# A change to a kernel

A Trainium2 kernel in raw Bass. Each change is traced through the code before it is run; then its result is given, and at the end why.

## The inputs

From the reference program:

~~~python
D_MODEL = 1024
BATCH = 1
SEQ = 512
DEPTH = 2
A_HEAD_DIM = 64
A_Q_HEADS = 8
A_KV_HEADS = 2
WINDOW = 128
ROPE_THETA = 10000.0
B_HEADS = 4
B_HEAD_DIM = 128
B_CONV = 4
B_CHUNK = 64
LRU_WIDTH = D_MODEL
LRU_BLOCKS = 4
LRU_CONV = 4
LRU_C = 8.0
D_FF = 4 * D_MODEL
A_Q_W = A_Q_HEADS * A_HEAD_DIM
A_KV_W = A_KV_HEADS * A_HEAD_DIM
B_W = B_HEADS * B_HEAD_DIM
HYB_SPLITS = (A_Q_W, A_KV_W, A_KV_W, 3 * B_W, B_W, B_HEADS, B_HEADS)
HYB_PROJ = A_Q_W + 2 * A_KV_W + 4 * B_W + 2 * B_HEADS
MIX_W = A_Q_W + B_W
N_HYB = (DEPTH + 1) // 2
N_REC = DEPTH // 2
DN_ALPHA = (2 * DEPTH) ** 0.25
DN_BETA = (8 * DEPTH) ** -0.25
LN_EPS = 1e-5
NORM_EPS = 1e-6
HEAD_DIM = 64
A_GROUPS = ((128, 1), (512, 4), (2048, 16))
A_HEADS_PER_GROUP = 4
A_HEADS = A_HEADS_PER_GROUP * len(A_GROUPS)
A_WIDTH = A_HEADS * HEAD_DIM
B_HEADS_2 = D_MODEL // HEAD_DIM
B_WIDTH = B_HEADS_2 * HEAD_DIM
N_A = DEPTH // 2
N_B = DEPTH - N_A
D_FF_2 = 2816
CONV_W = 3
ROPE_DIM = HEAD_DIM // 4
BLK = 128
def setup_inputs(seed=0):
    out = dict(first_inputs(seed))
    for name, value in second_inputs(seed + 1).items():
        if name != "x":
            out[name + "_2"] = value
    return out
def setup_inputs(seed=0):
    import zlib
    import numpy as np
    out = dict(_drawn_inputs(seed))
    spreads = {}
    factors = {'hyb_sinks': 26.336,
     'hyb_a_log': 3.104,
     'hyb_norm_w': 23.337,
     'rec_b_a': 51.386,
     'rec_b_x': 8.0,
     'conv_b_2': 4.932}
    for name, (base, spread) in spreads.items():
        noise = np.random.default_rng([zlib.crc32(name.encode()), seed]).standard_normal(out[name].shape)
        drawn = base * np.exp(spread * noise) if base else spread * noise
        out[name] = __import__('jax').numpy.asarray(drawn.astype(out[name].dtype))
    for name, factor in factors.items():
        out[name] = (out[name] * factor).astype(out[name].dtype)
    return out
~~~

## The kernel

This version passes the check below. Parts that the changes do not touch are left out, as marked.

~~~python
import numpy as np
import concourse.bass as bass
from concourse import mybir
from contextlib import ExitStack
from itertools import chain
F = mybir.dt.float32
R = mybir.dt.float32r
B16 = mybir.dt.bfloat16
ACT = mybir.ActivationFunctionType
ALU = mybir.AluOpType
AXX = mybir.AxisListType.X
T = 512
# ... lines 13 to 20 left out
VEC_AT = {}
_n = 0
for _name, _k in VEC_SIZES:
# ... lines 24 to 30 stand in the diff
    at, out = 0, {}
    for name, k in parts:
        out[name] = (at, k)
# ... lines 34 to 40 left out
def plan_units():
    plan = [("hyb", i, 8) for i in range(23)] + [("hwo", i, 8) for i in range(8)]
    def mlp(l):
        out = []
        for what, q in MLP_PARTS:
# ... lines 46 to 49 left out
        for what, q in FFN_PARTS:
# ... lines 51 to 70 left out
    def at(self, key, by=1):
        self.n += by
        self.value[key] = self.n
        return self.sem, by
    def at_all(self, keys):
        self.n += len(keys)
        for key in keys:
            self.value[key] = self.n
        return self.sem, len(keys)
class Lane:
    def __init__(self, e):
        self.e, self.met = e, {}
    def wait_ge(self, signal, key):
        if self.e is COUNT:
            return
        value = signal.value[key]
        if self.met.get(signal, 0) < value:
            self.met[signal] = value
            self.e.wait_ge(signal.sem, value)
class Count:
    def then_inc(self, sem, by):
        return self
    def op(self, *args, **kw):
# ... lines 94 to 100 stand in the diff
        def sb(name, shape, dt=F):
            return ctx.enter_context(nc.sbuf_tensor(name, shape, dt))
        signals = []
        def signal(name):
            signals.append(Signal(ctx.enter_context(nc.semaphore("s_" + name))))
# ... lines 106 to 115 left out
        TM = sb("TM", [128, 8, T])
# ... lines 117 to 119 left out
        CST = sb("CST", [128, len(SMALL) * 128])
        COL = sb("COL", [128, 256])
        identb = sb("IDB", [128, 128], B16)[:, :]
        causal = sb("CSL", [128, 128], B16)[:, :]
        VEC = sb("VEC", [128, NVEC])
        PS = [ctx.enter_context(nc.psum_tensor(f"ps{i}", [128, T], F)) for i in range(8)]
        cst = {n: CST[:, 128 * i:128 * i + 128] for i, n in enumerate(SMALL)}
        ident, ones, onesd = cst["ident"], cst["ones"], cst["onesd"]
        EPS5, EPS6 = COL[:, 254:255], COL[:, 255:256]
        S1, S2, RS = TM[:, 0, :], TM[:, 1, :], TM[:, 2, :]
# ... lines 130 to 134 left out
        def vec(name, i=0, n=1, lo=0, hi=128):
            a = VEC_AT[name] + i
            return VEC[lo:hi, a:a + n]
        def c_of(base, at, name, lo=0, hi=128):
            a, k = at[name]
            return base[lo:hi, a:a + k]
        def c0(name, lo=0, hi=128):
            return c_of(Yf, at0, name, lo, hi)
        def c2(name, lo=0, hi=128):
            return c_of(ARf[:, 18 * T:], at2, name, lo, hi)
# ... lines 145 to 155 left out
        for u, (name, at, kb) in enumerate(PLAN):
            UNIT.setdefault(name, []).append(u)
# ... lines 158 to 177 left out
        def split_for(split, lane, us, i, beside=0):
# ... lines 179 to 181 left out
        def split_last(split, lane, us, m, beside, last=True):
# ... lines 183 to 186 left out
        def claim(pe, b):
            for taken, key in pe.until.pop(b, []):
                pe.wait_ge(taken, key)
# ... lines 190 to 195 left out
        def unit(pe, u, b, xh, xl, ready, fill=None):
# ... lines 197 to 219 left out
        def unit_tok(pe, us, banks, ready, strided, fill=None):
            n = len(us)
            slots, w = sorted(u % NW for u in us), 128 * n
            slots = slice(slots[0], slots[-1] + 1, max(slots[-1] - slots[0], 1))
            for b in banks:
                claim(pe, b)
            for u in us:
                pe.wait_ge(w_lo, u)
            for t in range(4):
                c = w * (t % (4 // n))
                out = PS[banks[t * n // 4]][:, c:c + w]
                for k in range(8):
                    tk = slice(t, T, 4) if strided else slice(128 * t, 128 * t + 128)
                    wh = WH[:, slots, 128 * k:128 * k + 128]
                    wl = WL[:, slots, 128 * k:128 * k + 128]
                    pe.wait_ge(*ready[k])
                    pe.e.matmul(out, XH[:, k, tk], wh, start=k == 0, stop=False)
                    pe.e.matmul(out, XL[:, k, tk], wh, start=False, stop=False)
                    mm = pe.e.matmul(out, XH[:, k, tk], wl, start=False, stop=k == 7)
                    if t == 3 and k == 7:
                        mm.then_inc(*unit_done.at_all(us))
                    if fill and k % 2:
                        fill(4 * t + k // 2)
# ... lines 243 to 252 left out
        gate_act, gate_dve, gate_pool = signal("gate_act"), signal("gate_dve"), signal("gate_pool")
        cv_act, cv_dve = signal("cv_act"), signal("cv_dve")
        rp_in, rp_rot, rp_sin, rp_cos, rp_out = [signal("rp_" + n) for n in ("in", "rot", "sin", "cos", "out")]
# ... lines 256 to 262 left out
        def tables(act):
            act.e.preload_act_table_set("natural_log_exp_and_others")
# ... lines 265 to 300 left out
        def stat_act(act, n, m, v, y, ready):
# ... lines 302 to 310 left out
            act.e.activation(TM[:, 6 + m % 2, c], y[:, c], ACT.Square).then_inc(*st_sq.at((n, m, v)))
        def stat_dve(dve, n, m, v, y, mean):
# ... lines 313 to 315 left out
            if m:
# ... lines 317 to 319 left out
                dve.e.tensor_tensor(S2[:, c], S2[:, c], TM[:, 6 + m % 2, c], ALU.add).then_inc(*st_s2.at((n, m, v)))
# ... lines 321 to 336 left out
        def mean_pe(pe, n, v):
# ... lines 338 to 340 left out
            pe.e.matmul(PS[b][:, h], onesd, S1[:, h], start=True, stop=True).then_inc(*st_sum.at((n, v, 1)))
            pe.until[b] = [(ln_c, (n, 7, v))]
        def stats_pe(pe, n, v, mean):
# ... lines 344 to 346 left out
            pe.e.matmul(PS[b][:, h], onesd, S2[:, h], start=True, stop=True).then_inc(*st_sum.at((n, v, 2)))
# ... lines 348 to 385 left out
        def center_dve(dve, n, i, v):
# ... lines 387 to 390 left out
            dve.e.tensor_tensor(TM[:, 3 + i % 3, h], X[:, i, h], PS[b][:, h], ALU.subtract).then_inc(*ln_c.at((n, i, v)))
# ... lines 392 to 431 left out
        def squares_act(act, key):
            for m in range(8):
# ... lines 434 to 437 left out
                act.e.activation(TM[:, 6 + m % 2, :] if m else S1, X[:, m, :], ACT.Square).then_inc(*rs_sq.at((key, m)))
        def squares_dve(dve, key):
            for m in range(1, 8):
# ... lines 441 to 443 left out
                dve.e.tensor_tensor(S1, S1, TM[:, 6 + m % 2, :], ALU.add).then_inc(*rs_sum.at((key, m)))
        def squares_pe(pe, key):
            claim(pe, 4)
            pe.wait_ge(rs_sum, (key, 7))
            pe.e.matmul(PS[4][:, :], onesd, S1, start=True, stop=True).then_inc(*sq_sum.at(key))
# ... lines 449 to 470 left out
        def rms_add_pool(pool, n):
            for v in range(2):
                h = HALF[v]
                for i in ON_POOL[n]:
                    pool.wait_ge(ln_c, (n, "y", i, v))
                    pool.e.tensor_tensor(X[:, i, h], X[:, i, h], TM[:, 3 + i % 3, h], ALU.add).then_inc(*ln_p.at((n, "add", i, v)))
# ... lines 477 to 575 left out
        def start_sp(sp):
            xin = D["x"].rearrange("(k p) t -> p k t", p=128)
            for m in range(8):
                sp.e.dma_start(X[:, m:m + 1, :], xin[:, m:m + 1, :]).then_inc(*x_in[m].at(0, 16))
                if m == 0:
                    sp.e.dma_start(RAW[:, 0, 0:512], D["hyb"][0, :, 0:512]).then_inc(*raw_first.at(0, 16))
                    sp.e.dma_start(RAW[:, 0, 512:1024], D["hyb"][0, :, 512:1024]).then_inc(*raw[0].at(0, 16))
# ... lines 583 to 586 left out
        def start_pool(pool):
            pool.wait_ge(x_in[1], 0)
            pool.e.dma_start(VEC[:, :], D["vec"]).then_inc(*c_vec.at(0, 16))
            pool.e.dma_start(CST[:, :], D["small"]).then_inc(*c_cst.at(0, 16))
            pool.wait_ge(x_in[7], 0)
            pool.e.dma_start(Yf[:, 0:n0], D["c0"]).then_inc(*c_c0.at(0, 16))
        def start_act(act):
            for m in range(8):
                act.wait_ge(x_in[m], 0)
                act.e.activation(XH[:, m, :], X[:, m, :], ACT.Copy).then_inc(*x_hi.at(("hyb", m)))
# ... lines 597 to 606 left out
            act.e.activation(causal, cst["causal"], ACT.Copy).then_inc(*const_b.at(0))
        def start_dve(dve):
            dve.e.memset(EPS5, 1e-5)
            dve.e.memset(EPS6, 1e-6).then_inc(*eps_set.at(0))
            for m in range(8):
                dve.wait_ge(x_hi, ("hyb", m))
                dve.e.tensor_tensor(XL[:, m, :], X[:, m, :], f32(XH[:, m, :]), ALU.subtract).then_inc(*x_lo.at(("hyb", m)))
# ... lines 614 to 621 left out
        def conv_act(act, key, dst, ps, w, taps, first, u):
            act.wait_ge(unit_done, u)
            act.e.activation(dst, ps, ACT.Identity, bias=first, scale=w(taps - 1)).then_inc(*cv_act.at(key))
        def conv_dve(dve, key, dst, ps, w, taps):
            dve.wait_ge(cv_act, key)
            for j in range(taps - 2, -1, -1):
# ... lines 628 to 630 left out
                dve.e.scalar_tensor_tensor(dst[:, s:T], ps[:, 0:T - s], w(j), dst[:, s:T],
                                           ALU.mult, ALU.add).then_inc(*cv_dve.at((key, j)))
        def softplus_act(act, own, out, x, tmp, ready):
            u, w, l, d = tmp
# ... lines 635 to 646 left out
        def softplus_dve(dve, own, out, x, tmp):
            u, w, l, d = tmp
# ... lines 649 to 670 left out
            dve.wait_ge(gate_dve, (own, "l/d"))
            dve.e.tensor_tensor(l, l, u, ALU.mult).then_inc(*gate_dve.at((own, "log1p")))
            yield
# ... lines 674 to 696 stand in the diff
        OUT_BANKS = {"hwo": (4, 5, 6, 7), "rwo": (0, 1, 2, 4), "woa": (4, 5, 6, 7), "wob": (2, 4, 5, 7)}
        def mixed(key):
            return lambda m, v: (x_mix, (key, *earlier(m, v)))
# ... lines 700 to 722 left out
        def mix_out_act(act, name, n, first=True):
            if first:
                tables(act)
# ... lines 726 to 749 left out
        def mlp_act(act, l):
            w1, w2 = UNIT[f"w1_{l}"], UNIT[f"w2_{l}"]
            for what, q in MLP_PARTS:
                o = 16 * (q % 2)
                for m in range(8):
                    if what == "up":
                        u, p = w1[8 * q + m], 8 * q + m - 2
                        split_for(split_hi, act, w1, 8 * q + m, 3)
                        r, h = TM[:, 2 + m % 2, :], TM[:, 4 + m % 2, :]
# ... lines 759 to 883 left out
        def ffn_dve(dve, l, n, take):
            up = UNIT[f"up_{l}"]
            def taps(q, m, s):
                _, blk, pair = ffn_at(q, m, s)
                dst, u = pair[s], TM[:, 6 + s, :]
# ... lines 889 to 903 left out
            for what, q in FFN_PARTS:
                if what == "up":
                    for m in range(PARTS[q]):
                        for s in range(2):
# ... lines 908 to 916 left out
                            dve.e.tensor_tensor(TM[:, 6 + s, :], PS[b][:, :], RS, ALU.mult).then_inc(*f_u.at((l, q, m, s)))
# ... lines 918 to 1023 left out
        QKV, Z, QA = [sl(i) for i in range(12)], [sl(12 + i) for i in range(4)], [sl(16 + i) for i in range(4)]
        KA, VA, GR, BR = sl(20), sl(21), sl(22), sl(23)
        GROW = [sl(24 + i)[32:36, :] for i in range(5)]
        CH = [slice(128 * c, 128 * c + 128) for c in range(4)]
        QKA = QA + [KA]
# ... lines 1029 to 1036 left out
        def hybrid_in_pe(pe):
            us, ready = UNIT["hyb"], ready_of("hyb")
            claim(pe, 0)
            claim(pe, 1)
# ... lines 1041 to 1054 left out
            pe.until[1] = [(cv_dve, (("hyb", 0), 0))]
            for i in range(1, 12):
                b = (i + 1) % 4
                unit_or_done(pe, us[i + 1], b, i + 1 < 2, ready)
                pe.until[b] = [(cv_dve, (("hyb", i), 0))]
            pe.wait_ge(c_cst, 0)
            def norm(m):
                b = 4 + m % 2
                claim(pe, b)
                pe.wait_ge(nm_sq, m)
                pe.e.matmul(PS[b][:, :], ones, TM[:, 2 + m % 2, :], start=True, stop=True).then_inc(*nm_sum.at(m))
# ... lines 1066 to 1072 left out
            def columns():
                claim(pe, 6)
                claim(pe, 7)
                pe.wait_ge(gate_dve, ("decay", 3))
                pe.wait_ge(gate_act, "beta")
                for c, gs in enumerate(CH):
                    pe.e.matmul(PS[6][:, 4 * c:4 * c + 4], GR[32:36, gs], ident[32:36, 32:36], start=True, stop=True)
# ... lines 1080 to 1091 stand in the diff
                        delta_gates_pe(pe, i - 1)
                return fill
            for i in range(5):
                b = (17 + i) % 4
                unit(pe, us[17 + i], b, XHS, XLS, ready, behind(i))
                pe.until[b] = [(rp_in, ("hyb", i))]
# ... lines 1098 to 1104 stand in the diff
                unit(pe, u, b, XHS, XLS, ready)
        def hybrid_in_act(act):
            us = UNIT["hyb"]
# ... lines 1108 to 1113 left out
            def decay():
                tables(act)
# ... lines 1116 to 1120 left out
            for i in range(12):
                split_for(split_hi, act, us, i + 1, 2)
                w = lambda j, i=i: vec("hcw", 4 * i + j)
                conv_act(act, ("hyb", i), QKV[i], PS[(i + 1) % 4][:, :], w, 4, 0.0, us[i + 1])
                if i < 3:
                    act.wait_ge(cv_dve, (("hyb", i), 0))
# ... lines 1127 to 1130 left out
            for i in range(3, 12):
                act.wait_ge(cv_dve, (("hyb", i), 0))
                act.e.activation(QKV[i], QKV[i], ACT.Silu).then_inc(*act_own.at(("silu", i)))
            tables(act)
            act.wait_ge(c_c0, 0)
            act.e.activation(PICK, c0("sel"), ACT.Copy).then_inc(*act_own.at("pick"))
            act.e.activation(slide, c0("slide"), ACT.Copy).then_inc(*act_own.at("slide"))
            def finish(m):
                rs = TM[:, 4 + m % 2, :]
# ... lines 1140 to 1145 left out
            def begin(m):
# ... lines 1147 to 1149 left out
                act.e.activation(TM[:, 2 + m % 2, :], QKV[m], ACT.Square).then_inc(*nm_sq.at(m))
# ... lines 1151 to 1159 left out
            for i in range(5):
# ... lines 1161 to 1163 left out
                rope_act(act, ("hyb", i), us[17 + i], (17 + i) % 4, QKA[i], 0.125 if i < 4 else 1.0)
# ... lines 1165 to 1167 left out
                if i == 1:
                    act.wait_ge(gate_dve, "g columns")
                    act.e.activation(COL[:, 64:80], COL[:, 32:48], ACT.Exp).then_inc(*gate_act.at("columns"))
# ... lines 1171 to 1176 left out
            tables(act)
        def hybrid_in_dve(dve):
            us = UNIT["hyb"]
# ... lines 1180 to 1182 left out
            def decay():
# ... lines 1184 to 1189 left out
                for c, gs in enumerate(CH):
                    dve.e.tensor_tensor_scan(GR[32:36, gs], ones[32:36, :], GROW[0][:, gs], 0.0, ALU.mult, ALU.add).then_inc(*gate_dve.at(("decay", c)))
                    yield
            rows = decay()
            for i in range(12):
                split_for(split_lo, dve, us, i + 1, 2)
                w = lambda j, i=i: vec("hcw", 4 * i + j)
                conv_dve(dve, ("hyb", i), QKV[i], PS[(i + 1) % 4][:, :], w, 4)
# ... lines 1198 to 1222 left out
            def finish(m):
                dve.wait_ge(nm_rs, m)
                if m < 4:
                    dve.e.scalar_tensor_tensor(QKV[m], QKV[m], 128 ** -0.5, TM[:, 4 + m % 2, :], ALU.mult, ALU.mult).then_inc(*nm_out.at(m))
                else:
                    dve.e.tensor_tensor(QKV[m], QKV[m], TM[:, 4 + m % 2, :], ALU.mult).then_inc(*nm_out.at(m))
# ... lines 1229 to 1231 left out
                    finish(m)
                run(cut, 3)
            run(cut)
# ... lines 1235 to 1241 stand in the diff
                    dve.e.tensor_copy(COL[:, 48:64], PS[7][:, 0:16]).then_inc(*gate_dve.at("columns"))
                    for m in norms_beside(4)[0]:
                        finish(m)
                if i == 2:
                    dve.wait_ge(gate_act, "columns")
                    dve.wait_ge(gate_dve, "columns")
# ... lines 1248 to 1254 stand in the diff
            pool.wait_ge(c_c0, 0)
            for i in range(5):
                rope_pool(pool, ("hyb", i), QKA[i], c0("cos"))
# ... lines 1258 to 1263 left out
        def win_p(s, hp):
            return TM[:, s % 3, 256 * hp:256 * hp + win_keys(s)[1]]
        def win_pt(s, hp, x):
            return TM[:, 3 + s % 2, 256 * hp + 128 * x:256 * hp + 128 * x + 128]
# ... lines 1268 to 1270 left out
        def window_pe(pe):
            def scores(s):
# ... lines 1273 to 1275 left out
                pe.wait_ge(rp_out, ("hyb", 4))
                for hp in range(2):
                    if s:
                        pe.wait_ge(at_x, (s - 1, hp))
                    else:
                        claim(pe, 4 + hp)
                    pe.e.matmul(PS[4 + hp][:, 0:nk], identb, slide[:, 256 - nk:256], start=True, stop=False)
                for hp in range(2):
                    lo = 64 * hp
                    pe.e.matmul(PS[4 + hp][:, 0:nk], QA[j][lo:lo + 64, 128 * n:128 * n + 128], KA[lo:lo + 64, 128 * k0:128 * n + 128],
                                start=False, stop=True).then_inc(*at_s.at((s, hp)))
            def turn(s):
                if s:
                    pe.wait_ge(at_e, s - 1)
                else:
                    claim(pe, 6)
                for hp in range(2):
                    pe.wait_ge(at_n, (s, hp))
                    for x in range(win_keys(s)[1] // 128):
                        at = 256 * hp + 128 * x
                        mm = pe.e.transpose(PS[6][:, at:at + 128], win_p(s, hp)[:, 128 * x:128 * x + 128], ident)
                mm.then_inc(*at_t.at(s))
            def out(s):
                j, n = WIN[s]
                k0, nk = win_keys(s)
                if n == 0:
                    if j:
                        pe.wait_ge(at_out, j - 1)
                    else:
                        claim(pe, 7)
                pe.wait_ge(at_e, s)
                pe.wait_ge(ev_act, UNIT["hyb"][22])
                for x in range(nk // 128):
                    for hp in range(2):
                        lo = 64 * hp
                        mm = pe.e.matmul(PS[7][lo:lo + 64, 128 * n:128 * n + 128], VA[:, 128 * (k0 + x) + lo:128 * (k0 + x) + lo + 64],
# ... lines 1312 to 1346 left out
        def window_act(act):
            for i in range(len(WIN) + 3):
# ... lines 1349 to 1353 left out
                if 0 <= i - 2 < len(WIN):
# ... lines 1355 to 1361 left out
                    act.e.activation(TM[:, 3 + s % 2, :].rearrange("p (a b) -> p a b", a=2)[:, :, 0:nk],
# ... lines 1363 to 1383 left out
        spare = [sl(24 + i) for i in range(8)] + [TM[:, 5, :], TM[:, 6, :], TM[:, 7, :], Y[:, 7, :]]
# ... lines 1385 to 1393 left out
        def blocks(t, half=0):
            return t[:, 256 * half:256 * half + 256]
        def by64(t):
            return t.rearrange("p (c i) -> p c i", c=4)
        def level(l):
            return c0("lv")[:, 64 * l:64 * l + 64][:, None, :].broadcast_to([128, 4, 64])
# ... lines 1400 to 1402 left out
        KB = [sl(22), sl(23), TM[:, 2, :], TM[:, 3, :]]
        def delta_gates_pe(pe, h):
            for key, b, rows in (("g", 4, GP), ("b", 5, BP)):
                claim(pe, b)
# ... lines 1407 to 1417 left out
            act.wait_ge(d_dve[h], "dm")
            act.e.activation(d_, d_, ACT.Exp).then_inc(*d_act[h].at("dc"))
        def delta_gates_dve(dve, h):
            _, _, K, _, _, _, d_, _, _ = delta_tiles(h)
            kt = COL[:, 100 + 4 * h:104 + 4 * h]
            dve.wait_ge(d_pe[h], "g")
            dve.e.tensor_tensor(kt, PS[4][:, 127:T:128], gcol[:, :, h], ALU.subtract)
            dve.e.tensor_tensor(by4(d_), by4(PS[4][:, :]), along(gcol, h), ALU.subtract).then_inc(*d_dve[h].at("d0"))
            dve.wait_ge(d_dve[h], "d0")
            dve.e.tensor_scalar(d_, d_, 0.0, None, ALU.min).then_inc(*d_dve[h].at("dm"))
            dve.wait_ge(d_pe[h], "b")
            dve.e.tensor_tensor(KB[h], K, PS[5][:, :], ALU.mult).then_inc(*d_dve[h].at("kb"))
        def delta_gates_pool(pool, h):
            _, _, _, _, _, _, d_, e_, _ = delta_tiles(h)
            pool.wait_ge(d_act[h], "dc")
            pool.e.tensor_tensor(by4(d_), by4(d_), each(c0("mi")), ALU.mult).then_inc(*d_pool[h].at("m1"))
            pool.wait_ge(d_pool[h], "m1")
            pool.e.tensor_tensor(by4(e_), by4(d_), each(c0("ms")), ALU.mult).then_inc(*d_pool[h].at("m2"))
        def delta_pe(pe, h):
# ... lines 1437 to 1442 left out
            def turn(key, a):
                for gs in CH:
                    mm = pe.e.transpose(P[:, gs], a[:, gs], ident)
                mm.then_inc(*did.at(key))
            def halves(key, a, b):
                for c in range(4):
                    for lo in (0, 64):
                        mm = pe.e.matmul(P[lo:lo + 64, 64 * c:64 * c + 64], a(c, lo), b(c, lo), start=True, stop=True)
                mm.then_inc(*did.at(key))
            def block(t, half=0):
                return lambda c, lo: t[lo:lo + 64, 256 * half + 64 * c:256 * half + 64 * c + 64]
            def decays(c, lo):
                return c_[lo:lo + 64, 128 * c + lo:128 * c + lo + 64]
            claim(pe, h)
# ... lines 1457 to 1469 left out
            halves("tf", block(e_, 1), lambda c, lo: ident[lo:lo + 64, lo:lo + 64])
# ... lines 1471 to 1495 left out
            pe.wait_ge(pool, "ka")
# ... lines 1497 to 1520 left out
            pe.e.matmul(P, ones, a_, start=True, stop=True).then_inc(*did.at("n"))
# ... lines 1522 to 1560 left out
            dve.e.tensor_tensor(c_, P, e_, ALU.mult).then_inc(*did.at("at"))
# ... lines 1562 to 1607 left out
                    dve.e.tensor_copy(sn, P[:, 128:256]).then_inc(*did.at(("S", c)))
# ... lines 1609 to 1611 left out
                    dve.e.scalar_tensor_tensor(sn, so, gl[:, c:c + 1], P[:, 128:256], ALU.mult, ALU.add).then_inc(*did.at(("S", c)))
# ... lines 1613 to 1623 left out
        def delta_pool(pool, h):
# ... lines 1625 to 1640 left out
            pool.e.tensor_tensor(by4(a_), by4(K), along(bgcol, h), ALU.mult).then_inc(*did.at("ka"))
# ... lines 1642 to 1676 left out
        def hybrid_mix_dve(dve):
            dve.wait_ge(gate_dve, "beta*g columns")
            hybrid_rounds([delta_dve(dve, h) for h in range(4)], window_dve(dve),
                          lambda n: split_lo(dve, UNIT["hwo"][0] + AHEAD))
        def hybrid_mix_pool(pool):
# ... lines 1682 to 1684 left out
            pool.wait_ge(gate_dve, "beta*g columns")
# ... lines 1686 to 1893 left out
        QKV_UNITS = qkv_units()
        def rotated(what, jb):
            return (DQ if what == "q" else DK)[jb]
        def apart(t, jb):
            return t if jb < 2 else t.rearrange("p (i r) -> p r i", r=4)
        def beside4(t, jb):
            return t if jb < 2 else t.rearrange("p (r i) -> p r i", r=4)
# ... lines 1901 to 1928 left out
        def dil_scores_pe(pe, d):
# ... lines 1930 to 1945 left out
            pe.wait_ge(rp_out, ("dil", "q", jb))
            pe.wait_ge(rp_out, ("dil", "k", jb))
            for i, (n, cols, q, k, k0) in enumerate(blocks):
                for hp in range(2):
                    lo = 64 * hp
# ... lines 1951 to 1955 left out
        def dil_turn_pe(pe, d, hp):
            width = dil_blocks(d)[1]
            if (d, hp) == (0, 0):
                claim(pe, 7)
# ... lines 1960 to 1962 left out
            for x in range(0, width, 128):
                mm = pe.e.transpose(PS[7][:, x:x + 128], dil_p(d, hp)[:, x:x + 128], ident)
# ... lines 1965 to 2008 left out
        def dil_rows_pe(pe, cols, key, ready):
            for g in range(3):
                claim(pe, 4 + g)
                for event in ready:
                    pe.wait_ge(*event)
                for n in range(4):
                    ci = 16 * g + 4 * n
                    mm = pe.e.transpose(PS[4 + g][0:4, 128 * n:128 * n + 128], cols[:, ci:ci + 4], ident)
                mm.then_inc(*dl_p.at((key, g)))
        def dilated_in_pe(pe):
# ... lines 2019 to 2030 stand in the diff
                    turn_values_pe(pe, i - 12)
                if i >= 5:
                    run(steps, 1)
            for i, (us, banks, what, jb) in enumerate(QKV_UNITS):
                if what == "vv":
                    unit_tok(pe, us, banks, ready, False, lambda k, i=i: fill(i, k))
# ... lines 2037 to 2039 left out
                if i >= 3:
                    unit(pe, us[0], banks[0], XHS, XLS, ready, lambda k, i=i: fill(i, k))
# ... lines 2042 to 2053 stand in the diff
            for t in range(4):
                mm = pe.e.transpose(PS[6][:, 128 * t:128 * t + 128], RQ[:, 128 * t:128 * t + 128], ident)
            mm.then_inc(*nm_col.at(0))
            pe.until[6] = [(act_own, "1/rms columns")]
        nm_col, rp_cosd = signal("nm_col"), signal("rp_cosd")
        def turn_values_pe(pe, jb):
            claim(pe, 7)
            pe.wait_ge(dl_e, (7, 1))
            pe.wait_ge(ev_dve, UNIT["qkv"][12 + jb])
            for n in range(4):
                gs = slice(128 * n, 128 * n + 128)
                mm = pe.e.transpose(PS[7][:, gs], turned_values(jb)[:, gs], ident)
            mm.then_inc(*dl_p.at(("v", jb)))
            pe.until[7] = [(dl_e, ("v", jb))]
        def v_pair_act(act, dst, us, banks):
            act.wait_ge(unit_done, us[1])
            if us[0] % NW > us[1] % NW:
                dst = dst[::-1]
            for i, b in enumerate(banks):
                src = PS[b][:, :].rearrange("p (t n c) -> p t n c", t=2, n=2)
                for n in range(2):
                    v = act.e.activation(dst[n][:, 256 * i:256 * i + 256].rearrange("p (t c) -> p t c", t=2), src[:, :, n, :], ACT.Copy)
            v.then_inc(*ev_act.at(us[1]))
        def scaled_pair_act(act, dst, us, banks):
            act.wait_ge(unit_done, us[1])
            act.wait_ge(act_own, "1/rms columns")
            if us[0] % NW > us[1] % NW:
                dst = dst[::-1]
            for t in range(4):
                src = PS[banks[t // 2]][:, :].rearrange("p (t n c) -> p t n c", t=2, n=2)
                for n in range(2):
                    v = act.e.activation(dst[n][:, 128 * t:128 * t + 128], src[:, t % 2, n, :], ACT.Copy, scale=RC[:, t:t + 1])
# ... lines 2086 to 2104 left out
        def dilated_in_act(act):
            us0 = UNIT["qkv"]
            for i, (us, banks, what, jb) in enumerate(QKV_UNITS):
# ... lines 2108 to 2113 left out
                elif what == "v":
# ... lines 2115 to 2123 left out
                    if jb == 3:
# ... lines 2125 to 2127 left out
                        act.wait_ge(rp_out, ("dil", "k", 5))
                        act.wait_ge(rp_cos, ("dil", "k", 5))
# ... lines 2130 to 2132 left out
                        for g in range(3):
                            act.e.activation(WG[g], (c2("cos", 0, 36), c2("sin", 0, 36), DK[5][0:36, :])[g], ACT.Copy, scale=0.0).then_inc(*dl_g.at(("zero", g)))
                else:
                    if i == 8:
                        act.wait_ge(nm_col, 0)
                        act.e.activation(RC, PS[6][:, 0:T:128], ACT.Copy).then_inc(*act_own.at("1/rms columns"))
# ... lines 2139 to 2144 left out
                    rope_act(act, ("dil", what, jb), us[0], banks[0], beside4(rotated(what, jb), jb),
                             0.125 if what == "q" else 1.0, lambda bank, jb=jb: apart(bank, jb))
# ... lines 2147 to 2151 left out
        def dil_max_dve(dve, d):
            jb, ns = DIL[d]
            blocks, width = dil_blocks(d)
            for hp in range(2):
                dve.wait_ge(dl_s, (d, hp))
                if width == 384:
                    dve.e.reduce_max(dil_col(NM, d, hp, 0), PS[4 + hp][:, 0:128], AXX, negate=True)
                    dve.e.reduce_max(dil_col(NM, d, hp, 1), PS[4 + hp][:, 128:384], AXX, negate=True).then_inc(*dl_m.at((d, hp)))
                else:
                    dve.e.reduce_max(dil_col(NM, d, hp, ns[0], len(ns)), PS[4 + hp][:, :].rearrange("p (a b) -> p a b", a=len(ns)),
# ... lines 2162 to 2175 stand in the diff
            def rope(i):
# ... lines 2177 to 2182 stand in the diff
                dve.wait_ge(dve_own, "sin / rms")
                for j in range(3):
                    rope_sin(j)
                _, _, what, jb = QKV_UNITS[2]
                dve.wait_ge(pool_own, "cos / rms")
                dve.e.tensor_tensor(rotated(what, jb), rotated(what, jb), c2("cos"), ALU.mult).then_inc(*rp_cosd.at(("dil", what, jb)))
                for j in (0, 2, 1):
                    rope_add(j)
            def values(us, bank, jb):
                dve.wait_ge(unit_done, us[0])
                dve.e.tensor_tensor(beside4(turned_values(jb), jb), apart(PS[bank][:, :], jb), apart(RQ, jb), ALU.mult).then_inc(*ev_dve.at(us[0]))
# ... lines 2194 to 2201 stand in the diff
                        dil_max_dve(dve, 7)
                    if jb == 3:
                        dil_shift_dve(dve)
# ... lines 2205 to 2207 left out
                        dil_weights_dve(dve)
                        dil_rest_dve(dve)
                    values(us, banks[0], jb)
# ... lines 2211 to 2216 stand in the diff
                        rope(i - 1)
        def by_token(bank, g):
            if g == 0:
# ... lines 2220 to 2271 left out
        def dilated_in_pool(pool):
            pool.wait_ge(c_c2, 0)
            pool.wait_ge(st_r, ("ln", "x"))
            pool.e.tensor_tensor(c2("cos"), c2("cos"), RQ, ALU.mult).then_inc(*pool_own.at("cos / rms"))
            pool.wait_ge(pool_own, "cos / rms")
            for i, (us, banks, what, jb) in enumerate(QKV_UNITS[:12]):
                if i != 2:
                    rope_pool(pool, ("dil", what, jb), beside4(rotated(what, jb), jb), apart(c2("cos"), jb))
        def dilated_mix_pe(pe):
            pe.until[4], pe.until[5], pe.until[6] = [[(dl_r, ("sum", g))] for g in range(3)]
            ahead = beside(pe, UNIT["woa"][:3], OUT_BANKS["woa"], XHS[:6], XLS[:6], ready_of("woa", 6))
            for jb in range(6):
# ... lines 2284 to 2291 left out
                for d in [d for d in range(8) if DIL[d][0] == jb]:
                    for n, cols, q, k, k0 in dil_blocks(d)[0]:
                        nb = (cols.stop - cols.start) // 128
                        for x in range(nb):
                            for hp in range(2):
                                lo = 64 * hp
# ... lines 2298 to 2312 left out
        def dilated_mix_act(act):
            def take(jb):
                act.wait_ge(dl_o, jb)
                act.e.activation(apart(DQ[jb], jb), beside4(PS[jb % 2][:, :], jb), ACT.Copy).then_inc(*dl_v.at(jb))
# ... lines 2317 to 2365 left out
        def fox_scores_pe(pe, s):
            jb, n = FOX[s]
            nk = 128 * (n + 1)
            for hp in range(2):
                lo = 64 * hp
                if s:
                    pe.wait_ge(fx_x, (s - 1, hp))
                else:
                    claim(pe, 4 + hp)
                    pe.wait_ge(pool_own, "ones")
# ... lines 2376 to 2382 left out
            for hp in range(2):
                lo = 64 * hp
# ... lines 2385 to 2397 left out
        def fox_out_pe(pe, jb, ns):
# ... lines 2399 to 2404 left out
            for n in ns:
                s = 4 * jb + n
                for x in range(n + 1):
                    for hp in range(2):
                        lo = 64 * hp
# ... lines 2410 to 2598 left out
        def fox_in_pool(pool):
            pool.wait_ge(unit_done, UNIT["dn6_0"][-1])
            pool.e.memset(ONEB, 1.0).then_inc(*pool_own.at("ones"))
# ... lines 2602 to 2814 left out
        @block.vector
        def _(eng):
            vector_engine(lane(eng))
# ... lines 2818 to 2851 stand in the diff
    slide = np.where((dist >= 0) & (dist < 128), 0, NEG).astype(f)
    dil1 = np.where((dist >= 0) & (dist <= 128), 0, NEG).astype(f)
    dil3 = np.where((k <= q) & ((q - k) % 4 == 0), 0, NEG).astype(f)
# ... lines 2855 to 2857 left out
    row, col = idx[:, None] % 64, np.arange(64)[None, :]
    lv = []
    for l in range(6):
        j, i = (row, col) if l == 0 else (col, row)
        b = 1 << l
        lv.append(((i // (2 * b) == j // (2 * b)) & (i // b % 2 == 1) & (j // b % 2 == 0)).astype(f))
    lv = np.concatenate(lv, 1)
    idc = (row == col).astype(f)
    sel = np.zeros((128, 4, 128), f)
    sel2 = np.zeros((128, 2, 128), f)
    for h in range(4):
        sel[h, h, :] = 1
        sel[32 + h, h, :] = 1
# ... lines 2871 to 2879 stand in the diff
def kernel(**inputs):
    import numpy as _np
    import concourse.bacc as _bacc
    from concourse import mybir as _mybir
    from concourse.bass_utils import run_bass_kernel_spmd as _run
    I = {k: _np.asarray(v) for k, v in inputs.items()}
    f = _np.float32
    def units(w, kb=8):
        K, N = w.shape
        a = w.reshape(K // (128 * kb), kb, 128, N // 128, 128).transpose(0, 3, 2, 1, 4)
        return _np.ascontiguousarray(a).reshape(-1, 128, kb * 128)
    def pad(w, n):
        out = _np.zeros((w.shape[0], n), w.dtype)
# ... lines 2893 to 2896 left out
    w = I["hyb_w_in"][0]
    qa, ka, va, qkv, z, be, al = _np.split(w, [512, 640, 768, 2304, 2816, 2820], axis=1)
    small = _np.zeros((1024, 128), w.dtype)
# ... lines 2900 to 2906 stand in the diff
    A["hwo"] = units(_np.concatenate([wa, w[512:]], axis=0))
    for l in range(2):
        A[f"w1_{l}"] = units(I["mlp_w1"][l])
        A[f"w2_{l}"] = units(I["mlp_w2"][l])
        up = I["w_up_2"][l].reshape(1024, 2, 22, 128).transpose(0, 2, 1, 3).reshape(1024, 5632)
# ... lines 2912 to 2916 left out
    for w in (I["rec_w_a"][0], I["rec_w_x"][0]):
        a = w.reshape(4, 2, 128, 2, 128).transpose(0, 3, 2, 1, 4).reshape(2, 4, 128, 256)
        g.append(a.transpose(0, 2, 1, 3).reshape(2, 128, 1024))
    A["rwg"] = _np.ascontiguousarray(_np.stack(g, 1).reshape(4, 128, 1024))
# ... lines 2921 to 2928 left out
    def cols(v):
        return _np.ascontiguousarray(v.reshape(-1, 128).T)
    def taps(v):
        return v.reshape(v.shape[0], -1, 128).transpose(2, 1, 0).reshape(128, -1)
    def at(v, lo):
        out = _np.zeros((128, 1), f)
        out[lo:lo + v.shape[0], 0] = v
        return out
# ... lines 2937 to 2946 left out
    A["small"], A["c0"], A["c2"] = shape_constants()
# ... lines 2948 to 2956 left out
~~~

## The check

Each version is built for the chip and then run in the instruction-level simulator with its race detector on. The run must end, and the outputs must be finite and agree with the reference within bounds. A version can fail by a data race, a semaphore race, a deadlock, NaN or inf, wrong values, a read of memory that it has not written, or a refusal by the build. The simulator fills memory that was never written with NaN and refuses most reads of bytes that still belong to an earlier tile.

## Change 1, to the kernel above

~~~diff
--- before.py
+++ after.py
@@ -24,7 +24,9 @@
     VEC_AT[_name] = _n
     _n += _k
 NVEC = _n
-SMALL = ["ident", "onesd", "ones", "rot1", "rot2", "causal"]
+SMALL = ["ident", "onesd", "ones", "causal"]
+SWAP16 = [i ^ 16 for i in range(32)]
+SWAP8 = [i ^ 8 if i < 16 else i for i in range(32)]
 C0 = [("cos", 512), ("sin", 512), ("mi", 128), ("ms", 128), ("lv", 384), ("idc", 64), ("sel", 512), ("slide", 256)]
 C2 = [("cos", 512), ("sin", 512), ("dil1", 256), ("dil3", 128), ("sel2", 256)]
 def places(parts):
@@ -94,7 +96,7 @@
         return self
     matmul = transpose = activation = tensor_tensor = tensor_scalar = scalar_tensor_tensor = op
     tensor_copy = tensor_tensor_scan = reciprocal = reduce_max = reduce_sum = memset = op
-    dma_start = preload_act_table_set = op
+    dma_start = preload_act_table_set = stream_shuffle = op
 COUNT = Count()
 def build_program(nc, D):
     with ExitStack() as ctx:
@@ -674,23 +676,18 @@
             dve.wait_ge(gate_dve, (own, "log1p"))
             dve.e.scalar_tensor_tensor(out, x, 0.0, l, ALU.max, ALU.add).then_inc(*gate_dve.at((own, "out")))
             yield
-        def rope_pe(pe, key, u, b, dst, rot):
-            pe.until[b] = [(rp_in, key)]
-            rope_rot_pe(pe, key, dst, rot)
-        def rope_rot_pe(pe, key, dst, rot, b=6):
-            claim(pe, b)
-            pe.wait_ge(rp_in, key)
-            pe.e.matmul(PS[b][:, :], rot, dst, start=True, stop=True).then_inc(*rp_rot.at(key))
-            pe.until[b] = [(rp_sin, key)]
         def rope_act(act, key, u, b, dst, scale, view=lambda bank: bank):
             act.wait_ge(unit_done, u)
             act.e.activation(dst, view(PS[b][:, :]), ACT.Copy, scale=scale).then_inc(*rp_in.at(key))
         def rope_pool(pool, key, dst, cos):
             pool.wait_ge(rp_rot, key)
             pool.e.tensor_tensor(dst, dst, cos, ALU.mult).then_inc(*rp_cos.at(key))
+        def rope_turn_dve(dve, key, dst, tmp, swap):
+            dve.wait_ge(rp_in, key)
+            dve.e.stream_shuffle(tmp, dst, swap).then_inc(*rp_rot.at(key))
         def rope_dve(dve, key, dst, sin, tmp):
             dve.wait_ge(rp_rot, key)
-            dve.e.tensor_tensor(tmp, PS[6][:, :], sin, ALU.mult).then_inc(*rp_sin.at(key))
+            dve.e.tensor_tensor(tmp, tmp, sin, ALU.mult).then_inc(*rp_sin.at(key))
             dve.wait_ge(rp_sin, key)
             dve.wait_ge(rp_cos, key)
             dve.e.tensor_tensor(dst, dst, tmp, ALU.add).then_inc(*rp_out.at(key))
@@ -1080,12 +1077,8 @@
                     mm = pe.e.matmul(PS[7][:, 4 * c:4 * c + 4], BR[0:4, gs], ident[0:4, 0:4], start=True, stop=True)
                 mm.then_inc(*pe_own.at("columns"))
                 pe.until[6], pe.until[7] = [(gate_dve, "g columns")], [(gate_dve, "columns")]
-            def rotate(i):
-                rope_rot_pe(pe, ("hyb", i), QKA[i], cst["rot1"])
             def behind(i):
                 def fill(k):
-                    if k == 3 and i:
-                        rotate(i - 1)
                     if k == 3 and i == 0:
                         columns()
                     if k == 5 and i:
@@ -1098,7 +1091,7 @@
                 if i == 0:
                     for m in norms_beside(4)[0]:
                         norm(m)
-            unit_tok(pe, us[22:], (2,), ready, False, lambda k: rotate(4) if k == 5 else None)
+            unit_tok(pe, us[22:], (2,), ready, False)
             pe.until[2] = [(ev_act, us[22])]
         def unit_or_done(pe, u, b, done, ready):
             if not done:
@@ -1235,7 +1228,7 @@
             for i in range(5):
                 split_for(split_lo, dve, us, 17 + i)
                 if i:
-                    rope_dve(dve, ("hyb", i - 1), QKA[i - 1], c0("sin"), TM[:, (i - 1) % 2, :])
+                    rope_turn_dve(dve, ("hyb", i - 1), QKA[i - 1], TM[:, (i - 1) % 2, :], SWAP16)
                 if i == 0:
                     dve.wait_ge(pe_own, "columns")
                     dve.e.tensor_copy(COL[:, 32:48], PS[6][:, 0:16]).then_inc(*gate_dve.at("g columns"))
@@ -1248,7 +1241,9 @@
                     dve.e.tensor_tensor(COL[:, 64:80], COL[:, 64:80], COL[:, 48:64], ALU.mult).then_inc(*gate_dve.at("beta*g columns"))
                 if i:
                     delta_gates_dve(dve, i - 1)
+                    rope_dve(dve, ("hyb", i - 1), QKA[i - 1], c0("sin"), TM[:, (i - 1) % 2, :])
             split_for(split_lo, dve, us, 22)
+            rope_turn_dve(dve, ("hyb", 4), QKA[4], TM[:, 0, :], SWAP16)
             rope_dve(dve, ("hyb", 4), QKA[4], c0("sin"), TM[:, 0, :])
         def hybrid_in_pool(pool):
             pool.e.memset(Yf[:, 2560:3072], 0.0).then_inc(*pool_own.at("no pieces"))
@@ -2019,12 +2014,9 @@
             ready = ready_of("qkv")
             first_three_pe(pe, UNIT["qkv"], "qkv", norm_behind(pe, 3))
             steps = dil_steps_pe(pe)
-            rope_mid = []
             def fill(i, k):
                 if (i, k) == (4, 1):
                     squares_pe(pe, "ln")
-                if k in {3: (), 4: (2, 4, 6), 5: (1, 4)}.get(i, (3,)) and rope_mid:
-                    rope_rot_pe(pe, *rope_mid.pop(0))
                 if (i, k) == (7, 6):
                     norm_columns_pe(pe)
                 if k == 5 and i >= 14:
@@ -2042,12 +2034,8 @@
                 if what == "v":
                     pe.until[banks[0]] = [(ev_dve, us[0])]
                 else:
-                    key = ("dil", what, jb)
-                    pe.until[banks[0]] = [(rp_in, key)]
-                    rope_mid.append((key, rotated(what, jb), cst["rot2"], ROT_BANK(i)))
+                    pe.until[banks[0]] = [(rp_in, ("dil", what, jb))]
             run(steps)
-        def ROT_BANK(i):
-            return (6, 5, 7)[i] if i < 3 else 6
         def norm_columns_pe(pe):
             claim(pe, 6)
             pe.wait_ge(st_r, ("ln", "x"))
@@ -2162,14 +2150,19 @@
                                      AXX, negate=True).then_inc(*dl_m.at((d, hp)))
         def dilated_in_dve(dve):
             us0, sin = UNIT["qkv"], c2("sin")
+            def rope_tmp(i):
+                return TM[:, 3 + i if i < 3 else 6 + i % 2, :]
+            def rope_turn(i):
+                _, _, what, jb = QKV_UNITS[i]
+                rope_turn_dve(dve, ("dil", what, jb), rotated(what, jb), rope_tmp(i), SWAP8)
             def rope_sin(i):
                 _, _, what, jb = QKV_UNITS[i]
-                key, tmp = ("dil", what, jb), TM[:, 3 + i if i < 3 else 6 + i % 2, :]
+                key, tmp = ("dil", what, jb), rope_tmp(i)
                 dve.wait_ge(rp_rot, key)
-                dve.e.tensor_tensor(beside4(tmp, jb), beside4(PS[ROT_BANK(i)][:, :], jb), apart(sin, jb), ALU.mult).then_inc(*rp_sin.at(key))
+                dve.e.tensor_tensor(beside4(tmp, jb), beside4(tmp, jb), apart(sin, jb), ALU.mult).then_inc(*rp_sin.at(key))
             def rope_add(i):
                 _, _, what, jb = QKV_UNITS[i]
-                key, dst, tmp = ("dil", what, jb), rotated(what, jb), TM[:, 3 + i if i < 3 else 6 + i % 2, :]
+                key, dst, tmp = ("dil", what, jb), rotated(what, jb), rope_tmp(i)
                 dve.wait_ge(rp_sin, key)
                 dve.wait_ge(rp_cosd if i == 2 else rp_cos, key)
                 dve.e.tensor_tensor(dst, dst, tmp, ALU.add).then_inc(*rp_out.at(key))
@@ -2177,6 +2170,8 @@
                 rope_sin(i)
                 rope_add(i)
             def first_three():
+                for j in range(3):
+                    rope_turn(j)
                 dve.wait_ge(c_c2, 0)
                 dve.wait_ge(st_r, ("ln", "x"))
                 dve.e.tensor_tensor(sin, sin, RQ, ALU.mult).then_inc(*dve_own.at("sin / rms"))
@@ -2194,8 +2189,9 @@
             for i, (us, banks, what, jb) in enumerate(QKV_UNITS):
                 split_for(split_lo, dve, us0, us[0] - us0[0], 3)
                 if what == "vv":
+                    rope_turn(11)
+                    dil_max_dve(dve, 6)
                     rope(11)
-                    dil_max_dve(dve, 6)
                     split_lo(dve, us[1] + AHEAD)
                 elif what == "v":
                     if jb == 2:
@@ -2211,6 +2207,8 @@
                 else:
                     if i == 3:
                         first_three()
+                    if i > 3:
+                        rope_turn(i - 1)
                     if 5 <= i < 11:
                         dil_max_dve(dve, i - 5)
                     if i > 3:
@@ -2818,34 +2816,25 @@
         @block.gpsimd
         def _(eng):
             gpsimd_engine(lane(eng))
+PAIRED = [lo + 32 * half + i for lo in (0, 16) for half in (0, 1) for i in range(16)]
 def shape_constants():
     f = np.float32
     idx = np.arange(128)
-    small = np.zeros((6, 128, 128), f)
+    small = np.zeros((4, 128, 128), f)
     small[0] = np.eye(128)
     small[1] = 1.0 / 1024
     small[2] = 1.0
-    for i in range(128):
-        j = i % 64
-        if j < 32:
-            small[3, i + 32, i] = -1
-        else:
-            small[3, i - 32, i] = 1
-        if j < 8:
-            small[4, i + 8, i] = -1
-        elif j < 16:
-            small[4, i - 8, i] = 1
     NEG = -1e30
-    small[5] = np.where(idx[None, :] <= idx[:, None], 0, NEG)
+    small[3] = np.where(idx[None, :] <= idx[:, None], 0, NEG)
     small = small.transpose(1, 0, 2).reshape(128, -1)
-    def tables(half, theta):
+    def tables(half, theta, order):
         inv = (f(theta) ** (-np.arange(half, dtype=f) / f(half))).astype(f)
         ang = (np.arange(T, dtype=f)[:, None] * inv[None, :]).astype(f)
         cos, sin = np.ones((64, T), f), np.zeros((64, T), f)
         for k in range(2 * half):
             cos[k] = np.cos(ang[:, k % half])
-            sin[k] = np.sin(ang[:, k % half])
-        return np.tile(cos, (2, 1)), np.tile(sin, (2, 1))
+            sin[k] = np.sin(ang[:, k % half]) * (-1 if k < half else 1)
+        return np.tile(cos[order], (2, 1)), np.tile(sin[order], (2, 1))
     q, k = idx[:, None], idx[None, :]
     k2 = np.arange(256)[None, :]
     dist = q + 128 - k2
@@ -2871,9 +2860,9 @@
         sel[64 + h, h, :] = 1
         for lo in (0, 32):
             sel2[lo + h, h // 2, 64 * (h % 2):64 * (h % 2) + 64] = 1
-    cos, sin = tables(32, 10000.0)
+    cos, sin = tables(32, 10000.0, PAIRED)
     c0 = dict(cos=cos, sin=sin, mi=mi, ms=ms, lv=lv, idc=idc, sel=sel.reshape(128, -1), slide=slide)
-    cos, sin = tables(8, 500000.0)
+    cos, sin = tables(8, 500000.0, np.arange(64))
     c2 = dict(cos=cos, sin=sin, dil1=dil1, dil3=dil3, sel2=sel2.reshape(128, -1))
     return small, *(np.ascontiguousarray(np.concatenate([c[n] for n, _ in parts], 1), dtype=f)
                     for c, parts in ((c0, C0), (c2, C2)))
@@ -2900,7 +2889,8 @@
     small[:, 0:4] = be
     small[:, 32:36] = al
     order = [h for j in range(4) for h in (j, 4 + j)]
-    qa = qa.reshape(1024, 8, 64)[:, order].reshape(1024, 512)
+    qa = qa.reshape(1024, 8, 64)[:, order][:, :, PAIRED].reshape(1024, 512)
+    ka = ka.reshape(1024, 2, 64)[:, :, PAIRED].reshape(1024, 128)
     A["hyb"] = units(_np.concatenate([small, qkv, z, qa, ka, va], axis=1))
     w = I["hyb_w_out"][0]
     wa = w[:512].reshape(8, 64, 1024)[order].reshape(512, 1024)
~~~

### Trace

1. Inventory, in diff order.
   - SMALL drops rot1 and rot2; SWAP16 and SWAP8 appear.
   - Count gains `stream_shuffle`.
   - The PE rotation helpers go; `rope_turn_dve` writes tmp and raises rp_rot; `rope_dve` multiplies tmp in place.
   - hybrid PE loses `rotate` (bank 6).
   - hybrid DVE turns at the old rope place, and finishes after `delta_gates_dve`.
   - dilated PE loses rotations in banks 6, 5, 7.
   - dilated DVE gains `rope_turn`, into TM[3..5], then TM[6/7].
   - Host: `small` has 4 planes, sin is signed, c0 tables are permuted by PAIRED, and the qa and ka columns are permuted.

2. Constants. CST has width `len(SMALL) * 128` = 512. The host planes are 0 eye, 1 1/1024, 2 ones, 3 causal; SMALL is ident, onesd, ones, causal. The indices agree, and the DMA's 4*128 columns fit. The DRAM declaration of `small` is left out.

3. Does the first permutation give the same rotation? PAIRED is 0-15, 32-47, 16-31, 48-63. Position 0 holds dim 0 and position 16 holds dim 32; `i ^ 16` swaps them. Position 32 holds dim 16 and position 48 dim 48, swapped inside the second group of 32. The old matrix gave out[i] = -in[i+32] for i<32 and +in[i-32] above. The new sin carries -1 for k<32 before `sin[order]`, so the sign follows the original dim. cos is permuted alike. q and k take the same order, so their dot products are unchanged; va is untouched. `[:, order][:, :, PAIRED]` indexes (1024, 8, 64) correctly. A swap is its own inverse, so the mask's direction does not matter.

4. SWAP8 swaps 0-7 with 8-15 in every group of 32. Partitions 32-47 and 96-111 hold dims 32-47, which must not rotate. Does the swap spoil them? sin is zero for k >= 16, so tmp becomes 0 there, and cos is 1. The old matrix had signs -1 for j<8 and +1 for 8..15; the new sign -1 for k<8 matches.

5. Operand legality. The Trainium skill describes STREAM_SHUFFLE as a 32-way permute on VectorE; all masks stay inside 32 partitions and cover indices 0..31. Operands are [128,512] SBUF views, starting at partition 0. TM is fp32. The dtype of `sl(...)` and DQ/DK stands in left-out lines; they were operands of an fp32 matmul against CST, so four-byte data is indicated. `tensor_tensor(tmp, tmp, sin)` is elementwise in place at the same address.

6. Layout for jb >= 2. ACT writes `beside4(rotated)` from `apart(bank)`, so dst is in (r i) order. The shuffle copies dst's order into tmp. Then `beside4(tmp) * apart(sin)` pairs each token with its own sine, just as the old `beside4(PS)` did.

7. Local ordering. Turn: waits rp_in, reads dst, raises rp_rot. The multiply waits rp_rot, so no same-engine read-after-write is left to queue order. Pool's `dst *= cos` waits rp_rot, which now completes after the shuffle has read dst. The add waits rp_sin and rp_cos. For dilated i=2, DVE's own cos multiply follows `rope_sin(2)`, which waited rp_rot. All closed by printed lines.

8. Semaphore producers. rp_rot was PE's; PE's only increment is removed, so DVE alone raises it, in order hyb 0..4 then dil 0..11. rp_in stays ACT's. No value can be met by increments from two engines.

9. Hybrid scratch. i=1: turn(0) writes TM[0]. Did the removed PE path protect it from an earlier reader of TM[0]? The old path came after `columns()`. DVE at i=0 already does `dve.wait_ge(pe_own, "columns")`, before that write, and `columns()` waits for decay and beta. i=3 writes TM[0] again; its last reader is add(0) on DVE, issued in iteration 1, and Pool does not touch it. VectorE's queue is strict FIFO and the old code wrote TM[0] at the same distance. The last turn(4) reuses TM[0] after add(2). Between turn and multiply, `delta_gates_dve` runs; KB[2], KB[3] are TM[2], TM[3], spare holds TM[5..7], and norms use TM[2..5]. TM[0] and TM[1] stay clear.

10. Hybrid waits. Turn(i-1) waits rp_in(i-1), where the old rope waited for a rotation needing that same rp_in. No earlier dependency is added. Does moving the finish behind `delta_gates_dve` close a cycle? That helper waits d_pe g and b, made by PE in fill k=5 of unit i. The printed PE lines do not wait rp_out before `pe.wait_ge(rp_out, ("hyb", 4))` in the window. Split 17+i is issued before both. No cycle appears in the printed code; left-out parts of `delta_gates_pe` are not judged.

11. Removed claims. Bank 6 in hybrid now keeps until = "g columns", and window `turn(0)` claims it, waiting for DVE's copy of PS[6]. In the dilated part the old rotation claims on 6, 5, 7 vanish; pending until entries stay in the dictionary for the next claim: `norm_columns_pe` claims 6, `dil_turn_pe` claims 7, `dil_scores_pe` claims 5. After (7,6), until[6] is "1/rms columns", which covers ACT's read of PS[6]. No unclaimed reuse follows. The window's scores still wait rp_out hyb 4, a later value of a DVE-ordered count, so earlier q tiles are covered.

12. Dilated first three. `rope_turn(j)` now precedes `st_r ("ln","x")`, and writes TM[3], TM[4], TM[5]. Can Pool still be reading those? rp_in comes after unit_done, and a unit's matmuls wait `ready[k]` for all 8 rows of the split X. Those come from X after Pool's multiply, so Pool's reads are finished. The squares use S1 and TM[6/7], not TM[3..5]. The scratch of the left-out statistic lines is unseen. rp_in for units 0..2 was already needed by the old rotations, and DVE blocked on st_r there before too.

13. Dilated steady state. i=4: turn(3) writes TM[7]; i=5: turn(4) writes TM[6], now before `dil_max_dve(0)`; i=11: turn(10) writes TM[6]. The squares' use of TM[6/7] ended before st_r, awaited in `first_three`. TM[7] at i=6 follows add(3). Can turn(i-1), placed before max(i-5), deadlock? It needs ACT's copy of unit i-1. ACT would have to require max(i-5) before that copy, while those scores belong to PE's steps from unit i on. Printed lines show no such wait; some ACT lines are left out. In the vv branch turn(11) precedes max 6, where rope(11) stood before.

14. Coverage. Turns 0-2, then 3..10 from i=4..11, then 11: each key once before its sine multiply. Pool's unit loop waits the same keys except unit 2's, whose cos multiply is DVE's own.

15. Weighing. No fault was found. The riskiest new access is the early shuffle into TM[3..5], closed by rp_in behind unit_done behind all `ready[k]`. Next is the earlier rp_in wait in front of `dil_max_dve`. The forecast is that the version should pass, with leftover doubt on the left-out ACT and statistic lines.

Verdict before the run: it passes the check (chance of passing: 83 in 100).

### Result

The version failed with a data race.

~~~text
RaceCondition: Single-core race (core 0)
READ(COL) without proper synchronization with prior op WRITE(COL) which is DVE instruction #101, but this READ is only synchronized with DVE instructions through #99.
Prior Instruction I-18233 : DVE TensorCopy wait:S[s_pe_own]>=1 out=[dt.float32@COL_set+32:[[256, 128], [1, 16]]] in=[dt.float32@ps6_set:[[512, 128], [1, 16]]]  update:S[s_gate_dve]++1
Current Instruction I-18244 : DVE TensorTensor wait:S[s_d_pe0]>=1 out=[dt.float32@COL_set+100:[[256, 128], [1, 4]]] in=[dt.float32@ps4_set+127:[[512, 128], [128, 4]], dt.float32@COL_set+32:[[256, 128], [4, 4]]] op=AluOpType.subtract 
~~~

## Trying a fix

The message names two DVE instructions: I-18233, the copy of PS[6] into COL[:, 32:48] ("g columns", DVE #101), and I-18244, the `kt` subtraction in `delta_gates_dve(dve, 0)`, which reads COL from column 32. The reader waits only for `d_pe[0]` and is ordered with DVE through #99. Before the change, `rope_dve(0)` stood between them; its waits for `rp_sin`, raised by DVE after the copy, covered it. The change put `rope_turn_dve` there, which waits for ACT's `rp_in` alone, and moved `rope_dve` behind the gates. For h = 1 to 3 the wait for "columns" at i == 2 already covers the copy. The reader has to wait for "g columns"; putting that wait in the helper keeps the new order of turn, gates and finish.

~~~diff
--- before.py
+++ after.py
@@ -1416,4 +1416,5 @@
             _, _, K, _, _, _, d_, _, _ = delta_tiles(h)
             kt = COL[:, 100 + 4 * h:104 + 4 * h]
+            dve.wait_ge(gate_dve, "g columns")
             dve.wait_ge(d_pe[h], "g")
             dve.e.tensor_tensor(kt, PS[4][:, 127:T:128], gcol[:, :, h], ALU.subtract)
~~~

The wait meets the copy's own increment before either read of `gcol`, and the increment belongs to an earlier DVE instruction, so no deadlock arises. No count changes. The `KB` product stays covered by the wait for "d0", and each reuse of TM[0] and TM[1] by a turn follows a wait for a later `rp_sin`. The remaining risk is a second lost ordering, above all at the early turns into TM[3..5], where statistic lines are left out. Chance of passing: 80 in 100.

The patched version passed the check.

The run confirms that one wait on "g columns" removes the race and that no second lost ordering shows, the early turns into TM[3..5] included; the patched version was not run on a chip. The patch cures the fault and keeps the whole change. For h = 1 to 3 `Lane` drops the wait as already met, so the same line before the call at i == 1 would serve too.

## Why change 1 failed

The rule, from the message and the Trainium skill's VectorE page, is that a same-engine read after write on VectorE, with no explicit drain between, needs a semaphore. Besides `rope_dve`, a second cover went: PE's `rotate(0)` at k == 3 called `claim(pe, 6)`, which waits for `(gate_dve, "g columns")`, ahead of `delta_gates_pe`. That page also measured that one intervening DVE op removes the stale read. The "columns" copy and the shuffle intervene here, so likely only the checker objects (not run on a chip).

The trace in hindsight. Step 10 went wrong. It noted that the finish moved behind `delta_gates_dve`, but asked only whether a cycle arises, never which waits the reader thereby lost. Step 11 treated `claim(pe, 6)` as protection of the bank alone, although its `until[6]` entry also carried "g columns" through PE to DVE.

The printed code showed this: at i == 1 DVE waits for `rp_in`, then `d_pe[h]`, and the own-semaphore wait that exists for the columns stands under `if i == 2`.

Step 9 closed the reuse of TM[0] on "strict FIFO" and on the old distance, neither of which is completion. What closes it are the waits at i = 2 on DVE instructions later than add(0): first `dve.wait_ge(d_dve[h], "d0")` for h = 1, then the `rp_rot` and `rp_sin` waits of key 1.

To carry over. When a change removes a cross-engine hop or moves a block that holds an own-semaphore wait, list which earlier writes by the same engine those waits also covered. Then check that each remaining reader, here `delta_gates_dve` at h = 0, still has an explicit drain or a wait, direct or carried through another engine's wait and increment, on its producer or on a later compute instruction of that engine.
